# A change to a kernel

A Trainium2 kernel in Tile. Each change is traced through the code before it is run; then its result is given, and at the end why.

## The inputs

From the reference program:

~~~python
D_MODEL = 1024
BATCH = 1
SEQ = 256
DEPTH = 1
HEAD_DIM = 64
SB_HEADS = (D_MODEL // 2) // HEAD_DIM
DIFF_HEADS = (D_MODEL // 2) // (2 * HEAD_DIM)
SB_WIDTH = SB_HEADS * HEAD_DIM
DIFF_WIDTH = DIFF_HEADS * 2 * HEAD_DIM
MIX_WIDTH = SB_WIDTH + DIFF_WIDTH
IN_WIDTH = 3 * MIX_WIDTH
D_FF = -(-8 * D_MODEL // (3 * 256)) * 256
Q_BLOCK = 128
ROPE_THETA = 10000.0
NORM_EPS = 1e-6
SUBLN_EPS = 1e-5
DEPTH_2 = 2
N_Q_HEADS = 8
N_KV_HEADS = 2
Q_PER_KV = N_Q_HEADS // N_KV_HEADS
WINDOW = 128
ATTN_BLOCK = 128
ATTN_Q_WIDTH = N_Q_HEADS * HEAD_DIM
ATTN_KV_WIDTH = N_KV_HEADS * HEAD_DIM
N_RET_HEADS = 8
RET_KEY_DIM = 32
RET_VAL_DIM = 64
RET_CHUNK = 128
RET_QK_WIDTH = N_RET_HEADS * RET_KEY_DIM
RET_V_WIDTH = N_RET_HEADS * RET_VAL_DIM
D_FF_DENSE = 2816
N_EXPERTS = 8
TOP_K = 2
D_FF_EXPERT = 1408
N_DENSE_LAYERS = (DEPTH_2 + 1) // 2
N_MOE_LAYERS = DEPTH_2 // 2
IN_WIDTH_2 = sum(IN_SIZES)
DEEPNORM_ALPHA = (2 * DEPTH_2) ** 0.25
DEEPNORM_BETA = (8 * DEPTH_2) ** -0.25
def setup_inputs(seed=0):
    out = dict(first_inputs(seed))
    for name, value in second_inputs(seed + 1).items():
        if name != "x":
            out[name + "_2"] = value
    return out
def setup_inputs(seed=0):
    import zlib
    import numpy as np
    out = dict(_drawn_inputs(seed))
    spreads = {}
    factors = {'diff_q_norm_g': 4.317,
     'diff_k_norm_g': 5.42,
     'lambda_q1': 55.884,
     'lambda_k2': 2.822,
     'diff_subln_g': 4.792,
     'ffn_norm_g': 4.291,
     'ln_emb_g_2': 2.692,
     'ln_emb_b_2': 2.697,
     'b_gate_2': 52.355,
     'sink_logits_2': 61.75,
     'decay_fwd_2': 21.896,
     'decay_bwd_2': 22.016,
     'w_o_attn_2': 2.729,
     'router_b_2': 52.558}
    for name, (base, spread) in spreads.items():
        noise = np.random.default_rng([zlib.crc32(name.encode()), seed]).standard_normal(out[name].shape)
        drawn = base * np.exp(spread * noise) if base else spread * noise
        out[name] = jnp.asarray(drawn.astype(out[name].dtype))
    for name, factor in factors.items():
        out[name] = (out[name] * factor).astype(out[name].dtype)
    return out
~~~

## The kernel

This version passes the check below. Parts that the changes do not touch are left out, as marked.

~~~python
import math
from contextlib import ExitStack
import numpy as np
import concourse.bass as bass
import concourse.tile as tile
from concourse import mybir
from concourse._compat import with_exitstack
import concourse._compat as _compat
def _warn_once_fixed(msg, *args, **kwargs):
    kwargs.pop("level", None)
_compat.warn_once_per_call_stack = _warn_once_fixed
_compat.log.warn_once_per_call_stack = _warn_once_fixed
try:
    bass.log.warn_once_per_call_stack = _warn_once_fixed
except Exception:
    pass
F32 = mybir.dt.float32
F32R = mybir.dt.float32r
I32 = mybir.dt.int32
AF = mybir.ActivationFunctionType
OP = mybir.AluOpType
AX = mybir.AxisListType
P = 128
S = 256
D = 1024
KD = D // P
DFF = 2816
FFE = 1408
NE = 8
NEG = -1.0e30
ALPHA = 4.0 ** 0.25
RAW_BUFS = 4
PIECES = 6
NB4 = 7
NB2 = 16
LAM0 = 0.8 - 0.6 * math.exp(-0.3 * 0)
_C = {}
def _const_pack():
    p = np.arange(P, dtype=np.float32)[:, None]
    f = np.arange(P, dtype=np.float32)[None, :]
    cols = {}
    cols["ident"] = (p == f)
    cols["ntri"] = -(p >= f).astype(np.float32)
    cols["ones"] = np.ones((P, P))
    cols["before"] = (p < f)
    cols["sbias"] = np.where(f > p, 0.0, NEG)
    cols["zero"] = np.zeros((P, P))
    cols["sbias1"] = np.where(f > p, 0.0, NEG)
    cols["dzero"] = np.zeros((P, P))
    cols["dbias"] = np.where(f <= p, 0.0, NEG)
    cols["iota"] = np.repeat(f, P, 0)
    c = np.arange(-P, S, dtype=np.float32)[None, :]
    dist = np.abs(p - c)
    cols["adist"] = np.where(dist <= P, dist, 1.0e32)
    cols["diag_f"] = np.maximum(f - p, 0)
    cols["diag_b"] = np.maximum(p - f, 0)
    cols["mask_f"] = (f >= p)
    cols["mask_b"] = (p > f)
    cols["up1"] = np.repeat(f + 1, P, 0)
    cols["down"] = np.repeat(P - 1 - f, P, 0)
    cols["rows"] = (p // 32 == np.arange(4)[None, :])
    half = 32
    inv = (np.float32(10000.0) ** (-np.arange(half, dtype=np.float32) / np.float32(half))).astype(np.float32)
    for t in range(2):
        ang = ((np.arange(P, dtype=np.float32) + t * P)[:, None] * inv[None, :]).astype(np.float32)
        c, s = np.cos(ang), np.sin(ang)
        cols[f"cos{t}"] = c
        cols[f"nsin{t}"] = -s
        cols[f"sin{t}"] = s
    off = 0
    arrs = []
    for n, a in cols.items():
        a = np.ascontiguousarray(a, dtype=np.float32)
        _C[n] = (off, off + a.shape[1])
        off += a.shape[1]
        arrs.append(a)
    return np.concatenate(arrs, axis=1)
CONSTS = _const_pack()
class Null:
    def __getattr__(self, n):
        return self
    def __call__(self, *a, **k):
        return self
    def __getitem__(self, i):
        return self
    def __enter__(self):
        return self
    def __exit__(self, *a):
        return False
    def __gt__(self, o):
        return self
class Weights:
    def __init__(self, b, plan):
        self.b, self.plan = b, plan
        self.pieces = []
        for i, (name, r0, kt, c0, n, perm) in enumerate(plan or []):
            for k in range(0, kt, 2):
                self.pieces.append((i, k, min(2, kt - k), n, perm))
        self.raw, self.conv = {}, {}
        self.nraw = self.nconv = self.used = self.done_ = self.lag = 0
        self.left = {i: (t[2] + 1) // 2 for i, t in enumerate(plan or [])}
        self.freed = 0
        self.dry = plan is None
        self.list = []
        self.ap = None
    def want(self, name, r0, kt, c0, n, perm=False):
        if self.dry:
            self.list.append((name, r0, kt, c0, n, perm))
            return [(min(2, kt - k), Null(), Null()) for k in range(0, kt, 2)]
        out = []
        for k in range(0, kt, 2):
            i, kk, kn, nn, _ = self.pieces[self.used]
            assert (self.plan[i][:5], kk) == ((name, r0, kt, c0, n), k), (self.plan[i], name, r0, c0)
            while self.nconv <= self.used:
                self.convert()
            h, l = self.conv.pop(self.used)
            out.append((kn, h, l))
            self.used += 1
        return out
    def done(self, n=1):
        self.done_ += n
    def load(self):
        i = self.nraw
        name, r0, kt, c0, n, perm = self.plan[i]
        raw = self.b.rawp.tile([P, 4, 512], F32, name="raw")[:, :kt, :n]
        w = self.ap(name)
        self.b.nc.sync.dma_start(raw, w[r0:r0 + kt * P, c0:c0 + n].rearrange("(k p) c -> p k c", p=P))
        self.raw[i] = raw
        self.nraw += 1
    def convert(self):
        nc = self.b.nc
        i, k, kn, n, perm = self.pieces[self.nconv]
        while self.nraw <= i:
            self.load()
        src = self.raw[i][:, k:k + kn]
        hi = self.b.wh.tile([P, 2, 512], F32R, name="wh")[:, :kn, :n]
        lo = self.b.wl.tile([P, 2, 512], F32R, name="wl")[:, :kn, :n]
        if perm:
            for j in range(kn):
                s = src[:, j].rearrange("p (g i d) -> p i g d", g=2, i=4)
                h, o = (v[:, j].rearrange("p (i g d) -> p i g d", g=2, i=4) for v in (hi, lo))
                nc.scalar.activation(h, s, AF.Copy)
                nc.vector.tensor_sub(o, s, h)
        else:
            nc.scalar.activation(hi, src, AF.Copy)
            nc.vector.tensor_sub(lo, src, hi)
        self.conv[self.nconv] = (hi, lo)
        self.nconv += 1
        self.left[i] -= 1
        if not self.left[i]:
            del self.raw[i]
            self.freed += 1
    def pump(self):
        if self.dry:
            return
        while self.nconv < len(self.pieces) and self.nconv < self.lag + PIECES:
            self.convert()
        while self.nraw < len(self.plan) and self.nraw < self.freed + RAW_BUFS:
            self.load()
        self.lag = self.done_
class Build:
    def __init__(self, tc, ctx, a, out, stop=None, start=None, plan=None):
        self.tc, self.nc, self.a, self.out = tc, tc.nc, a, out
        self.stop, self.start = stop, start
        pool = lambda name, bufs, **kw: ctx.enter_context(tc.tile_pool(name=name, bufs=bufs, **kw))
        self.const = pool("const", 1)
        self.rawp = pool("raw", RAW_BUFS)
        self.wh = pool("wh", PIECES)
        self.wl = pool("wl", PIECES)
        self.act = pool("act", 1)
        self.tmp = pool("tmp", 2)
        self.small = pool("small", 2)
        self.ps = pool("ps", 8, space=bass.MemoryType.PSUM)
        self.W = Weights(self, plan)
        self.W.ap = self.weight
        self.threads = []
        self.regs = {}
    def weight(self, name):
        ap = self.a[name[0]]
        for i in name[1:]:
            if isinstance(i, str):
                if i not in self.regs:
                    t, j = self.regsrc[i]
                    self.regs[i] = self.nc.sync.value_load(t[0:1, j:j + 1], min_val=0, max_val=NE - 1)
                ap = ap[bass.ds(self.regs[i], 1)][0]
            else:
                ap = ap[i]
        return ap
    def spawn(self, g, delay=0):
        def late():
            for _ in range(delay):
                yield
            yield from g
        t = late()
        self.threads.append(t)
        return t
    def step(self):
        for t in list(self.threads):
            if next(t, "end") == "end":
                self.threads.remove(t)
    def tick(self):
        self.W.pump()
        self.step()
    def join(self, *ts):
        while any(t in self.threads for t in ts):
            self.tick()
    def join_all(self):
        while self.threads:
            self.tick()
    def _view(self, v, shape):
        if len(shape) == 2:
            v = v.rearrange("p (a b) -> p a b", a=shape[0])
        elif len(shape) == 3:
            v = v.rearrange("p (a b c) -> p a b c", a=shape[0], b=shape[1])
        return v
    def _b(self, shape, name, dt, tag, cap, bufs):
        n = 1
        for s in shape:
            n *= s
        assert n <= cap
        t = self.tmp.tile([P, cap], dt, name=name, tag=tag, bufs=bufs)
        return self._view(t[:, :n], shape)
    def b4(self, shape, name, dt=F32):
        return self._b(shape, name, dt, "b4", 1024, NB4)
    def b2(self, shape, name, dt=F32):
        return self._b(shape, name, dt, "b2", 512, NB2)
    def bank(self, shape, name="bank"):
        t = self.ps.tile([P, 512], F32, name=name, tag="bank")
        n = 1
        for s in shape:
            n *= s
        return self._view(t[:, :n], shape)
    def c(self, n, a=0, b=None):
        s, e = _C[n]
        return self.cpack[:, s + a:e if b is None else s + b]
    def xT_tiles(self, name="xT"):
        h = self.act.tile([P, KD, S], F32R, name=name + "h", tag="xTh", bufs=2)
        l = self.act.tile([P, KD, S], F32R, name=name + "l", tag="xTl", bufs=2)
        return h, l
    def nat_tiles(self, name):
        return [self.act.tile([P, D], F32, name=f"{name}{t}", tag="xnat", bufs=4) for t in range(2)]
    def mm3(self, out, xh, xl, wh, wl, start, stop):
        mm = self.nc.tensor.matmul
        mm(out, xh, wh, start=start, stop=False)
        mm(out, xh, wl, start=False, stop=False)
        mm(out, xl, wh, start=False, stop=stop)
    def nat_unit(self, ps, x, t, k0, piece, start, stop):
        kn, wh, wl = piece
        ts = slice(t * P, (t + 1) * P)
        for k in range(kn):
            self.mm3(ps, x[0][:, k0 + k, ts], x[1][:, k0 + k, ts], wh[:, k], wl[:, k],
                     start and k == 0, stop and k == kn - 1)
    def natural(self, name, c0, n, x, r0=0, kt=KD, k0=0, ps=None, start=True, stop=True, outer=False, after=None):
        if ps is None:
            ps = [self.bank([n], "nat") for _ in range(2)]
        if outer:
            ps_ = []
            for g in range(0, kt, 4):
                ps_ += self.W.want(name, r0 + g * P, min(4, kt - g), c0, n)
            for t in range(2):
                k = 0
                for p in ps_:
                    self.nat_unit(ps[t], x, t, k0 + k, p, start and k == 0, stop and k + p[0] == kt)
                    k += p[0]
                if t == 0:
                    self.tick()
                if after:
                    after(t)
            self.W.done(len(ps_))
            self.tick()
            return ps
        k = 0
        for g in range(0, kt, 4):
            for p in self.W.want(name, r0 + g * P, min(4, kt - g), c0, n):
                for t in range(2):
                    self.nat_unit(ps[t], x, t, k0 + k, p, start and k == 0, stop and k + p[0] == kt)
                k += p[0]
                self.W.done()
                self.tick()
        return ps
    def transposed(self, name, c0, n, x, perm=False):
        xh, xl = x
        nj = n // P
        ps = [self.bank([2, S], "tr") for _ in range((nj + 1) // 2)]
        mm = self.nc.tensor.matmul
        kw = dict(skip_group_check=True)
        for g in range(0, KD, 4):
            kb = g
            for kn, wh, wl in self.W.want(name, g * P, 4, c0, n, perm):
                for j in range(nj):
                    o = ps[j // 2][:, j % 2, :]
                    for k in range(kn):
                        a, b = wh[:, k, j * P:(j + 1) * P], wl[:, k, j * P:(j + 1) * P]
                        first = kb + k == 0
                        mm(o, a, xh[:, kb + k], start=first and j % 2 == 0, stop=False, **kw)
                        mm(o, a, xl[:, kb + k], start=False, stop=False, **kw)
                        mm(o, b, xh[:, kb + k], start=False, stop=(kb + k == KD - 1), **kw)
                kb += kn
                self.W.done()
                self.tick()
        return ps
    def split(self, hi, lo, src, scale=None):
        nc = self.nc
        if scale is None:
            nc.scalar.activation(hi, src, AF.Copy)
            nc.vector.tensor_sub(lo, src, hi)
        else:
            nc.scalar.activation(hi, src, AF.Copy, scale=scale)
            nc.vector.scalar_tensor_tensor(lo, src, scale, hi, op0=OP.mult, op1=OP.subtract)
    def to_T(self, x, src, t, k0=0, nk=KD, scale=None, s0=0):
        ts = slice(t * P, (t + 1) * P)
        for g in range(0, nk, 4):
            n = min(4, nk - g)
            ps = self.bank([n, P], "tp")
            for k in range(n):
                self.nc.tensor.transpose(ps[:, k], src[:, s0 + (g + k) * P:s0 + (g + k + 1) * P], self.ident)
            self.split(x[0][:, k0 + g:k0 + g + n, ts], x[1][:, k0 + g:k0 + g + n, ts], ps, scale)
    def rstd(self, out, ms, eps, n=1):
        nc = self.nc
        nc.gpsimd.tensor_scalar(out, ms, eps, None, op0=OP.add)
        nc.gpsimd.tensor_tensor(out, out, self.mhalf[:, :n], op=OP.pow)
    def vec(self, src, n=D, name="vec"):
        t = self.b4([n], name) if n > 512 else self.b2([n], name)
        self.nc.gpsimd.dma_start(t, src[None, :].to_broadcast([P, n]))
        return t
    def bcast(self, src, n, name):
        t = self.small.tile([P, n], F32, name=name, bufs=2)
        self.nc.gpsimd.dma_start(t, src[None, :].to_broadcast([P, n]))
        return t
    def rms(self, x, g):
        nc = self.nc
        ms = self.small.tile([P, 2], F32, name="ms")
# ... lines 333 to 336 left out
        rs = self.small.tile([P, 1], F32, name="rs")
# ... lines 338 to 343 left out
    def ln_stats(self, st, x, i):
        self.nc.vector.bn_stats(st[:, i], x[:, i * 512:(i + 1) * 512])
    def ln_apply(self, out, x, st, g, b):
        nc = self.nc
        mv = self.small.tile([P, 2], F32, name="lnmv")
        nc.vector.bn_aggr(mv, st)
        rs = self.small.tile([P, 1], F32, name="rs")
        self.rstd(rs, mv[:, 1:2], 1e-5)
        for i in range(2):
            sl = slice(i * 512, (i + 1) * 512)
            nc.vector.scalar_tensor_tensor(out[:, sl], x[:, sl], mv[:, 0:1], g[:, sl], op0=OP.subtract, op1=OP.mult)
        for i in range(2):
            sl = slice(i * 512, (i + 1) * 512)
            nc.vector.scalar_tensor_tensor(out[:, sl], out[:, sl], rs, b[:, sl], op0=OP.mult, op1=OP.add)
    def st(self):
        return self.small.tile([P, 2, 6], F32, name="lnst")
    def setup(self):
        nc, a = self.nc, self.a
        self.x = self.nat_tiles("x")
        for t in range(2):
            nc.sync.dma_start(self.x[t], a["x"][0, t * P:(t + 1) * P, :])
        self.ident = self.const.tile([P, P], F32, name="ident")
        nc.scalar.dma_start(self.ident, a["consts"][:, 0:P])
        self.mhalf = self.const.tile([P, 8], F32, name="mhalf")
        nc.vector.memset(self.mhalf, -0.5)
        self.nones = self.const.tile([P, P], F32, name="nones")
        nc.vector.memset(self.nones, -1.0)
        self.cpack = self.const.tile([P, CONSTS.shape[1]], F32, name="cpack")
# ... lines 372 to 429 left out
    def rotary(self):
# ... lines 431 to 434 left out
        for nm, gname, sc in (("q", "diff_q_norm_g", 0.125), ("k", "diff_k_norm_g", 1.0)):
            i = "qk".index(nm)
            nc.gpsimd.dma_start(gains[:, i], a[gname][0][None, :].to_broadcast([P, 64]))
            g = gains[:, i].rearrange("p (a b) -> p a b", a=2)
            if sc != 1.0:
                nc.gpsimd.tensor_scalar(g, g, sc, None, op0=OP.mult)
            for t in range(2):
                A, B = (tab[:, 4 * i + 2 * t + j].rearrange("p (a b) -> p a b", a=2) for j in range(2))
# ... lines 443 to 447 left out
    def lam(self):
# ... lines 449 to 453 left out
        ls = self.small.tile([1, 2], F32, name="ls", bufs=1)
# ... lines 455 to 457 left out
        le = self.small.tile([1, 2], F32, name="le", bufs=1)
        nc.scalar.activation(le, ls, AF.Exp)
        nl1 = self.small.tile([1, 1], F32, name="nl1", bufs=1)
# ... lines 461 to 463 left out
        nlam = self.small.tile([P, 1], F32, name="nlam", bufs=1)
        nc.vector.tensor_copy(nlam, nlp)
        return nlam
    def block1(self):
# ... lines 468 to 479 left out
        rot = self.rotary()
        for nm in "qk":
            dT[nm] = self.b4([4, S], "d" + nm + "T")
        tq = [self.spawn(self.diff_rope(dq[t], rot["q", t], dT["q"], t), t) for t in range(2)]
# ... lines 484 to 490 left out
        def sb_qk(dst, c0, sc):
            ps = self.transposed(w, c0, 512, xT)
            for j in range(2):
                nc.scalar.activation(dst[:, 2 * j:2 * j + 2], ps[j], AF.Copy, scale=sc)
# ... lines 495 to 526 left out
        def finish(t, acc):
            if t is None:
                if self.stop != "b1":
                    ln.extend(self.vec(a[f"ln_emb_{v}_2"]) for v in "gb")
                return
            st = self.st()
            for hf in range(2):
                sl = slice(hf * 512, (hf + 1) * 512)
                nc.vector.tensor_add(x2[t][:, sl], x1[t][:, sl], acc[hf])
                self.ln_stats(st, x2[t], hf)
            if self.stop != "b1":
                self.ln_apply(x2[t], x2[t], st, *ln)
# ... lines 539 to 541 left out
    def diff_rope(self, ps, rot, dst, t):
        nc = self.nc
        A, B = rot
        sq = self.b2([512], "dsq")
        nc.scalar.activation(sq, ps, AF.Square, scale=0.125)
        ms = self.small.tile([P, 8], F32, name="dms")
        nc.vector.tensor_reduce(ms, sq.rearrange("p (g d) -> p g d", g=8), axis=AX.X, op=OP.add)
        rs = self.small.tile([P, 8], F32, name="drs")
# ... lines 550 to 587 left out
        for r in range(2):
            cu = self.bank([384], "cu")
            mm(cu, self.c("ntri"), sp[:, r], start=True, stop=False)
            mm(cu[:, P:S], self.nones, sp[:, r, 256:384], start=False, stop=True)
            nc.vector.tensor_add(zm[:, r], zm[:, r], cu)
        yield
        nc.scalar.activation(zm, zm, AF.Exp)
        yield
        o = self.bank([S], "o")
        for r in range(2):
            hc = slice((2 * i + r) * 64, (2 * i + r + 1) * 64)
            oo = o[r * 64:(r + 1) * 64]
            mm(oo, vs[0][:, hc], zm[:, r, 0:256], start=True, stop=False)
            mm(oo[:, P:S], vs[1][:, hc], zm[:, r, 256:384], start=False, stop=True)
        self.split(mixT[0][:, i], mixT[1][:, i], o)
    def diff(self, t, dT, vd, nlam, gs, mixT):
        nc = self.nc
        mm = nc.tensor.matmul
        qT, kT = dT["q"], dT["k"]
        z0 = _C["dzero"][0]
        ke = (t + 1) * P
        nh = 512 // ke
        bias = self.cpack[:, z0 + P - t * P:z0 + 2 * P]
        E, M = [], []
        for c in range(2):
            rows = slice(c * 64, (c + 1) * 64)
            e = self.b4([4, ke], "de")
            m = self.small.tile([P, 4], F32, name="dm")
            for h0 in range(0, 4, nh):
                s = self.bank([nh, ke], "ds")
                for h in range(nh):
                    mm(s[:, h], qT[rows, h0 + h, t * P:(t + 1) * P], kT[rows, h0 + h, 0:ke],
                       start=True, stop=True)
                nc.vector.tensor_add(e[:, h0:h0 + nh], s, bias[:, None].to_broadcast([P, nh, ke]))
            nc.vector.tensor_reduce(m, e, axis=AX.X, op=OP.max, negate=True)
            yield
            l = self.small.tile([P, 4], F32, name="dl")
            for h in range(4):
                nc.scalar.activation(e[:, h], e[:, h], AF.Exp, bias=m[:, h:h + 1], accum_out=l[:, h:h + 1])
            r = self.small.tile([P, 4], F32, name="dr")
            nc.vector.reciprocal(r, l)
            if c == 1:
                nc.vector.tensor_scalar(r, r, nlam, None, op0=OP.mult)
            E.append(e)
            M.append(r)
        yield
        for h in range(4):
            nc.vector.tensor_scalar(E[1][:, h], E[1][:, h], M[1][:, h:h + 1], None, op0=OP.mult)
            nc.vector.scalar_tensor_tensor(E[0][:, h], E[0][:, h], M[0][:, h:h + 1], E[1][:, h],
                                           op0=OP.mult, op1=OP.add)
        yield
        aT = []
        for kt in range(t + 1):
            tp = self.bank([4, P], "tp")
            for h in range(4):
                nc.tensor.transpose(tp[:, h], E[0][:, h, kt * P:(kt + 1) * P], self.ident)
            at = self.b2([4, P], "daT")
            nc.scalar.activation(at, tp, AF.Copy)
            aT.append(at)
        yield
        while len(vd) < 2:
            yield
        o = self.bank([4, P], "do")
        for h in range(4):
            for kt in range(t + 1):
                mm(o[:, h], aT[kt][:, h], vd[kt][:, h * P:(h + 1) * P], start=(kt == 0 and h == 0),
                   stop=(kt == t), skip_group_check=True)
        sq = self.b2([4, P], "dsq")
        nc.scalar.activation(sq, o, AF.Square, scale=128.0 ** -0.5)
        ms = self.small.tile([P, 4], F32, name="oms")
        nc.vector.tensor_reduce(ms, sq, axis=AX.X, op=OP.add)
        rs = self.small.tile([P, 4], F32, name="ors")
        self.rstd(rs, ms, 1e-5, 4)
        yield
        n = self.b2([4, P], "dn")
        nc.vector.tensor_mul(n, o, rs[:, :, None].to_broadcast([P, 4, P]))
        nc.vector.tensor_mul(n, n, gs[:, None].to_broadcast([P, 4, P]))
        yield
        self.to_T(mixT, n.rearrange("p a b -> p (a b)"), t, 4, 4)
    def log_sigmoid(self, x, shape, name):
        nc = self.nc
        e = self.small.tile(shape, F32, name=name + "e")
        nc.scalar.activation(e, x, AF.Abs)
        nc.scalar.activation(e, e, AF.Exp, scale=-1.0)
        nc.scalar.activation(e, e, AF.Ln, bias=1.0)
        lg = self.small.tile(shape, F32, name=name)
        nc.vector.scalar_tensor_tensor(lg, x, 0.0, e, op0=OP.min, op1=OP.subtract)
        return lg
    def decays(self, l):
        nc, a = self.nc, self.a
        tab = {}
        for d, nm in (("f", "decay_fwd_2"), ("b", "decay_bwd_2")):
            x = self.bcast(a[nm][l], 8, "dec" + d)
            lg = self.log_sigmoid(x, [P, 8], "lg" + d)
            T = self.b4([8, P], "Ddiag" + d)
            for h in range(8):
                nc.scalar.activation(T[:, h], self.c("diag_" + d), AF.Exp, scale=lg[:, h:h + 1])
            nc.gpsimd.tensor_mul(T, T, self.c("mask_" + d)[:, None].to_broadcast([P, 8, P]))
            tab["diag" + d] = T
            yield
            lr = self.small.tile([P, 2], F32, name="lgr" + d)
            lj = self.small.tile([P, 4], F32, name="lgj")
            for g in range(2):
                nc.vector.scalar_tensor_tensor(lj, lg[:, 4 * g:4 * g + 4], 1.0, self.c("rows"), op0=OP.mult,
                                               op1=OP.mult, accum_out=lr[:, g:g + 1])
            T = self.b2([2, 2, P], "Doff" + d)
            for g in range(2):
                for j, nm2 in enumerate(("up1", "down")):
                    nc.scalar.activation(T[:, j, g], self.c(nm2), AF.Exp, scale=lr[:, g:g + 1])
            tab["off" + d] = T
            yield
        self.D_ = tab
    def mixer(self, l, x, finish):
        nc, a = self.nc, self.a
        self.silu_done = False
        xT = self.xT_tiles()
        self.to_T(xT, x[0], 0)
        w = ("w_in_2", l)
        yT = self.xT_tiles("yT")
        tD = self.spawn(self.decays(l), 1)
        sink = self.bcast(a["sink_logits_2"][l], 8, "sink")
        rv = []
        ps = self.natural(w, 1280, 512, xT, outer=True,
                          after=lambda t: self.to_T(xT, x[1], 1) if t == 0 else None)
        for t in range(2):
            pv = ps[t].rearrange("p (h d) -> p h d", h=8)
            mu = self.small.tile([P, 8], F32, name="rvmu")
            nc.vector.tensor_reduce(mu, pv, axis=AX.X, op=OP.add)
            nc.vector.tensor_scalar(mu, mu, -1.0 / 64.0, None, op0=OP.mult)
            v = self.b2([8, 64], "rv")
            nc.vector.tensor_add(v, pv, mu[:, :, None].to_broadcast([P, 8, 64]))
            rv.append(v)
        aq = self.b4([4, S], "aq")
        ps = self.transposed(w, 0, 512, xT, perm=True)
        for j in range(2):
            nc.scalar.activation(aq[:, 2 * j:2 * j + 2], ps[j], AF.Copy, scale=0.125)
        ps = self.transposed(w, 512, 512, xT)
        akv = self.b2([2, S], "akv")
        nc.scalar.activation(akv, ps[0], AF.Copy)
        rq = self.b2([2, S], "rq")
        nc.scalar.activation(rq, ps[1], AF.Copy)
        tw = [self.spawn(self.windowed(t, aq, akv, sink, yT), 5 * t) for t in range(2)]
        ps = self.transposed(w, 1024, 256, xT)
        rk = self.b2([2, S], "rk")
        nc.scalar.activation(rk, ps[0], AF.Copy, scale=32.0 ** -0.5)
        av = self.b2([2, P], "av")
        tp = self.bank([2, P], "tp")
        for t in range(2):
            nc.tensor.transpose(tp[:, t], akv[:, 1, t * P:(t + 1) * P], self.ident)
        nc.scalar.activation(av, tp, AF.Copy)
        self.av = av
        self.join(tD)
        sg = {}
        for i, d in enumerate("fb"):
            ps = self.natural(w, 1792 + 512 * i, 512, xT)
            for t in range(2):
                sg[d, t] = self.b2([512], "sg" + d)
                nc.scalar.activation(sg[d, t], ps[t], AF.Copy)
        tr = self.spawn(self.retention(rq, rk, rv, sg, yT))
        gate = {}
        def merge_gate(j):
            bg = self.vec(a["b_gate_2"][l, j * 512:(j + 1) * 512], 512, "bg")
            ps = self.natural(w, 2816 + 512 * j, 512, xT)
            for t in range(2):
                g = self.b2([512], "gate")
                nc.vector.tensor_add(g, ps[t], bg)
                gate[j, t] = g
        merge_gate(0)
        merge_gate(1)
        self.join(*tw)
        for d in "fb":
            for t in range(2):
                nc.scalar.activation(sg[d, t], sg[d, t], AF.Silu)
        self.silu_done = True
        mg = [self.b4([D], "mg") for _ in range(2)]
        y = yT[0][:, 0:4], yT[1][:, 0:4]
        for hf in range(2):
            for t in range(2):
                nc.scalar.activation(gate[hf, t], gate[hf, t], AF.Tanh, scale=0.5)
            ps = self.natural(("w_o_attn_2", l), hf * 512, 512, y, kt=4)
            for t in range(2):
                nc.vector.scalar_tensor_tensor(mg[t][:, hf * 512:(hf + 1) * 512], gate[hf, t], 1.0, ps[t],
                                               op0=OP.add, op1=OP.mult)
        merge_gate(2)
        merge_gate(3)
        self.join(tr)
        mT = self.xT_tiles("mT")
        y = yT[0][:, 4:8], yT[1][:, 4:8]
        def merged(hf, t, ps):
            g = gate[2 + hf, t]
            sl = slice(hf * 512, (hf + 1) * 512)
            nc.vector.scalar_tensor_tensor(g, g, 1.0, ps, op0=OP.add, op1=OP.mult)
            nc.vector.tensor_add(mg[t][:, sl], mg[t][:, sl], g)
            yield
            self.to_T(mT, mg[t], t, 4 * hf, 4, scale=0.5, s0=hf * 512)
        tm = []
        for hf in range(2):
            for t in range(2):
                nc.scalar.activation(gate[2 + hf, t], gate[2 + hf, t], AF.Tanh, scale=0.5)
            ps = self.natural(("w_o_ret_2", l), hf * 512, 512, y, kt=4)
            tm.append([self.spawn(merged(hf, t, ps[t])) for t in range(2)])
        acc = [[self.bank([512], "acc") for _ in range(2)] for _ in range(2)]
        self.join(*tm[0])
        for _ in self.down(("w_out_2", l), acc, 0, 512, [v[:, 0:4] for v in mT], True, False):
            pass
        self.join(*tm[1])
        finish(None, None)
        for t in self.down(("w_out_2", l), acc, 512, 512, [v[:, 4:8] for v in mT], False, True):
            finish(t, acc[t])
        self.tick()
    def windowed(self, t, aq, akv, sink, yT):
        nc = self.nc
        mm = nc.tensor.matmul
        dist = self.c("adist", P - t * P, P - t * P + S)
        ts = slice(t * P, (t + 1) * P)
        e = [self.b4([4, S], "we") for _ in range(2)]
        m = self.small.tile([P, 8], F32, name="wm")
        for g in range(2):
            rows = slice(g * 64, (g + 1) * 64)
            for i0 in range(0, 4, 2):
                s = self.bank([2, S], "ws")
                for i in range(2):
                    mm(s[:, i], aq[rows, i0 + i, ts], akv[rows, 0, :], start=True, stop=True)
                    slope = 2.0 ** (-8.0 * (4 * g + i0 + i + 1) / 8.0)
                    nc.vector.scalar_tensor_tensor(e[g][:, i0 + i], dist, -slope, s[:, i],
                                                   op0=OP.mult, op1=OP.add)
                yield
            nc.vector.tensor_reduce(m[:, 4 * g:4 * g + 4], e[g], axis=AX.X, op=OP.max)
        nc.vector.tensor_max(m, m, sink)
        ds = self.small.tile([P, 8], F32, name="wds")
        nc.vector.tensor_sub(ds, sink, m)
        nm = self.small.tile([P, 8], F32, name="wnm")
        nc.vector.tensor_scalar(nm, m, -1.0, None, op0=OP.mult)
        l = self.small.tile([P, 8], F32, name="wl_")
        nc.scalar.activation(ds, ds, AF.Exp)
        for h in range(8):
            eh = e[h // 4][:, h % 4]
            nc.scalar.activation(eh, eh, AF.Exp, bias=nm[:, h:h + 1], accum_out=l[:, h:h + 1])
            if h == 3:
                yield
        yield
        nc.vector.tensor_add(l, l, ds)
        r = self.small.tile([P, 8], F32, name="wr")
        nc.vector.reciprocal(r, l)
        for h in range(8):
            eh = e[h // 4][:, h % 4]
            nc.vector.tensor_scalar(eh, eh, r[:, h:h + 1], None, op0=OP.mult)
        yield
        prev = None
        def values(i, pT):
            o = self.bank([P], "wo")
            for r in range(2):
                g = (2 * i + r) // 4
                for kt in range(2):
                    mm(o[r * 64:(r + 1) * 64], self.av[:, kt, g * 64:(g + 1) * 64], pT[:, r, kt],
                       start=(kt == 0), stop=(kt == 1))
            self.split(yT[0][:, i, ts], yT[1][:, i, ts], o)
        for i in range(4):
            tp = self.bank([2, 2, P], "tp")
            for r in range(2):
                h = 2 * i + r
                for kt in range(2):
                    nc.tensor.transpose(tp[:, r, kt], e[h // 4][:, h % 4, kt * P:(kt + 1) * P], self.ident)
            pT = self.b2([2, 2, P], "wpT")
            nc.scalar.activation(pT, tp, AF.Copy)
            if prev:
                values(*prev)
            prev = (i, pT)
            yield
        values(*prev)
    def retention(self, rq, rk, rv, sg, yT):
        nc = self.nc
        mm = nc.tensor.matmul
        D_ = self.D_
        t0, t1 = slice(0, P), slice(P, S)
        off = {}
        for d, qt, kt in (("f", t1, t0), ("b", t0, t1)):
            q_, k_ = self.b2([2, P], "rqo"), self.b2([2, P], "rko")
            up, down = D_["off" + d][:, 0], D_["off" + d][:, 1]
            if d == "f":
                nc.gpsimd.tensor_mul(q_, rq[:, :, qt], up)
                nc.gpsimd.tensor_mul(k_, rk[:, :, kt], down)
            else:
                nc.gpsimd.tensor_mul(q_, rq[:, :, qt], down)
                nc.gpsimd.tensor_mul(k_, rk[:, :, kt], up)
            off[d] = (q_, k_)
        yield
        res = [self.b2([512], "rres") for _ in range(2)]
        for hg in range(2):
            y = [self.bank([2, 4, 64], "ry") for _ in range(2)]
            prev = None
            def values(h4, A, O):
                h = hg * 4 + h4
                v0, v1 = rv[0][:, h], rv[1][:, h]
                k = dict(skip_group_check=True)
                mm(y[0][:, 0, h4], A[:, 0, 0], v0, start=h4 == 0, stop=True, **k)
                mm(y[1][:, 0, h4], O[:, 0], v0, start=h4 == 0, stop=False, **k)
                mm(y[1][:, 0, h4], A[:, 0, 1], v1, start=False, stop=True, **k)
                mm(y[0][:, 1, h4], A[:, 1, 0], v0, start=False, stop=False, **k)
                mm(y[0][:, 1, h4], O[:, 1], v1, start=False, stop=True, **k)
                mm(y[1][:, 1, h4], A[:, 1, 1], v1, start=False, stop=True, **k)
            for h4 in range(4):
                h = hg * 4 + h4
                rows = slice(h4 * 32, (h4 + 1) * 32)
                z = self.bank([4, P], "rz")
                tpos = dict(tile_position=(h4 * 32, 0))
                mm(z[:, 0], rk[rows, hg, t0], rq[rows, hg, t0], start=True, stop=True, **tpos)
                mm(z[:, 1], rk[rows, hg, t1], rq[rows, hg, t1], start=True, stop=True, **tpos)
                mm(z[:, 2], off["f"][1][rows, hg], off["f"][0][rows, hg], start=True, stop=True, **tpos)
                mm(z[:, 3], off["b"][1][rows, hg], off["b"][0][rows, hg], start=True, stop=True, **tpos)
                A, O = self.b2([2, 2, P], "rA"), self.b2([2, P], "rO")
                for i, d in enumerate("fb"):
                    nc.vector.tensor_mul(A[:, i], z[:, 0:2], D_["diag" + d][:, h][:, None].to_broadcast([P, 2, P]))
                nc.scalar.activation(O, z[:, 2:4], AF.Copy)
                if prev:
                    values(*prev)
                prev = (h4, A, O)
                yield
            values(*prev)
            ms_ = []
            for t in range(2):
                sq = self.b2([8, 64], "rsq")
                yv = y[t].rearrange("p a b d -> p (a b) d")
                nc.scalar.activation(sq, yv, AF.Square, scale=0.125)
                ms = self.small.tile([P, 8], F32, name="rms_")
                nc.vector.tensor_reduce(ms, sq, axis=AX.X, op=OP.add)
                rs = self.small.tile([P, 8], F32, name="rrs")
                self.rstd(rs, ms, 1e-5, 8)
                n = self.b2([8, 64], "rn")
                nc.vector.tensor_mul(n, yv, rs[:, :, None].to_broadcast([P, 8, 64]))
                ms_.append(n)
            while not self.silu_done:
                yield
            for t in range(2):
                nf = ms_[t].rearrange("p (a b) d -> p a (b d)", a=2)
                sl = slice(hg * 256, (hg + 1) * 256)
                for i, d in enumerate("fb"):
                    nc.vector.tensor_mul(nf[:, i], nf[:, i], sg[d, t][:, sl])
                nc.vector.tensor_add(res[t][:, sl], nf[:, 0], nf[:, 1])
            yield
        for t in range(2):
            self.to_T(yT, res[t], t, 4, 4)
    def route(self, x, xT):
        nc, a = self.nc, self.a
        mm = nc.tensor.matmul
        rw, rwh, rwl = self.b2([KD, NE], "rw"), self.b2([KD, NE], "rwh", F32R), self.b2([KD, NE], "rwl", F32R)
        nc.gpsimd.dma_start(rw, a["router_w_2"][0].rearrange("(k p) e -> p k e", p=P))
        self.split(rwh, rwl, rw)
        rb = self.bcast(a["router_b_2"][0], NE, "rb")
        keep = lambda shape, name, dt=F32: self.small.tile(shape, dt, name=name, bufs=1)
        self.gate, self.rank = keep([P, 2, NE], "gate"), keep([P, 2, NE], "rank")
        sel = keep([P, 2, NE], "sel")
        iota8, iota = self.c("iota")[:, :NE], self.c("iota")
        for t in range(2):
            ps = self.bank([NE], "lg")
            for k in range(KD):
                ts = slice(t * P, (t + 1) * P)
                self.mm3(ps, xT[0][:, k, ts], xT[1][:, k, ts], rwh[:, k], rwl[:, k], k == 0, k == KD - 1)
            lg = self.small.tile([P, NE], F32, name="lgt")
            nc.vector.tensor_add(lg, ps, rb)
            v = self.small.tile([P, 8], F32, name="top")
            nc.vector.max(v, lg)
            ix = self.small.tile([P, 8], mybir.dt.uint32, name="topi")
            nc.vector.max_index(ix, v, lg)
            fx = self.small.tile([P, 2], F32, name="topf")
            nc.vector.tensor_copy(fx, ix[:, 0:2])
            e = self.small.tile([P, 4], F32, name="tope")
            nc.vector.tensor_sub(e[:, 0:1], v[:, 1:2], v[:, 0:1])
            nc.scalar.activation(e[:, 1:2], e[:, 0:1], AF.Exp)
            nc.vector.tensor_scalar(e[:, 2:3], e[:, 1:2], 1.0, None, op0=OP.add)
            nc.vector.reciprocal(e[:, 2:3], e[:, 2:3])
            nc.vector.tensor_mul(e[:, 3:4], e[:, 1:2], e[:, 2:3])
            o1 = self.small.tile([P, NE], F32, name="oh1")
            o2 = self.small.tile([P, NE], F32, name="oh2")
            nc.vector.tensor_scalar(o1, iota8, fx[:, 0:1], None, op0=OP.is_equal)
            nc.vector.tensor_scalar(o2, iota8, fx[:, 1:2], None, op0=OP.is_equal)
            nc.vector.tensor_add(sel[:, t], o1, o2)
            nc.vector.tensor_scalar(o2, o2, e[:, 3:4], None, op0=OP.mult)
            nc.vector.scalar_tensor_tensor(self.gate[:, t], o1, e[:, 2:3], o2, op0=OP.mult, op1=OP.add)
        rp = self.bank([3, NE], "rk")
        k = dict(skip_group_check=True)
        before, ones = self.c("before"), self.c("ones")
        mm(rp[:, 0], before, sel[:, 0], start=True, stop=True, **k)
        mm(rp[:, 1], ones, sel[:, 0], start=False, stop=False, **k)
        mm(rp[:, 1], before, sel[:, 1], start=False, stop=True, **k)
        mm(rp[:, 2], ones, sel[:, 0], start=False, stop=False, **k)
        mm(rp[:, 2], ones, sel[:, 1], start=False, stop=True, **k)
        nc.vector.scalar_tensor_tensor(self.rank, rp[:, 0:2], 1.0, sel, op0=OP.add, op1=OP.mult)
        nc.vector.tensor_scalar(self.rank, self.rank, -1.0, None, op0=OP.add)
        cnt = keep([P, 8], "cnt")
        nc.vector.tensor_copy(cnt, rp[:, 2])
        cs = keep([P, 8], "cs")
        c1 = keep([P, 8], "c1")
        nc.vector.tensor_copy(c1, cnt)
        nc.vector.memset(c1[:, 0:1], -1.0)
        nc.vector.max(cs, c1)
        io = keep([P, 8], "io", mybir.dt.uint32)
        nc.vector.max_index(io, cs, c1)
        hot = keep([P, 1], "hot")
        nc.vector.tensor_copy(hot, io[:, 0:1])
        ishot = keep([P, NE], "ishot")
        nc.vector.tensor_scalar(ishot, iota8, hot, None, op0=OP.is_equal)
        d = keep([P, NE], "dperm")
        nc.vector.tensor_scalar(d, iota8, -1.0, 7.0, op0=OP.mult, op1=OP.add)
        nc.vector.tensor_mul(d, d, ishot)
        nc.vector.tensor_add(d, d, iota8)
        nc.vector.tensor_copy(d[:, 7:8], hot)
        self.place = keep([P, NE], "place", I32)
        nc.vector.tensor_copy(self.place, d)
        oth = keep([P, 8], "oth")
        nc.vector.tensor_scalar(oth, ishot, -1000.0, None, op0=OP.mult)
        nc.vector.tensor_add(oth, oth, cnt)
        nc.vector.max(cs, oth)
        nc.vector.max_index(io, cs, oth)
        of = keep([P, 8], "orderf")
        nc.vector.tensor_copy(of, io)
        self.order = keep([P, 4], "order", I32)
        nc.vector.tensor_copy(self.order[:, 0:2], of[:, 0:2])
        nf = keep([P, 8], "nfull")
        nc.vector.tensor_scalar(nf, cs, 128.5, None, op0=OP.is_gt)
        no = keep([P, 1], "noverf")
        nc.vector.tensor_reduce(no, nf, axis=AX.X, op=OP.add)
        nc.vector.tensor_copy(self.order[:, 2:3], no)
# ... lines 1011 to 1014 left out
        for src, dst in ((self.rank, self.prank), (self.gate, self.pgate)):
            for t in range(2):
# ... lines 1017 to 1022 left out
                for r in range(2):
                    oh = self.small.tile([P, NE], F32, name="ohr")
# ... lines 1025 to 1034 left out
    def gather(self, cols):
# ... lines 1036 to 1055 left out
        PT = self.b2([2, S], "PT", F32R)
# ... lines 1057 to 1066 left out
        g = self.small.tile([P, 2], F32, name="gslot")
# ... lines 1068 to 1137 left out
    def combine(self, t, blks, ys, comb, first, last):
        mm = self.nc.tensor.matmul
        for hf in range(2):
            if first:
                comb[t][hf] = self.bank([512], "comb")
            for i, (_, _, PT, _) in enumerate(blks):
                for j, part in enumerate(ys[len(blks) * hf + i]):
                    mm(comb[t][hf], PT[:, t * P:(t + 1) * P], part, start=(first and i == 0 and j == 0),
                       stop=(last and i == len(blks) - 1 and j == 1), skip_group_check=True)
# ... lines 1147 to 1155 left out
        def add(t, first):
            for hf in range(2):
                sl = slice(hf * 512, (hf + 1) * 512)
                if first:
                    nc.vector.scalar_tensor_tensor(x2[t][:, sl], x[t][:, sl], ALPHA, comb[t][hf],
                                                   op0=OP.mult, op1=OP.add)
                else:
                    nc.vector.tensor_add(x2[t][:, sl], x2[t][:, sl], comb[t][hf])
# ... lines 1164 to 1166 left out
        def fetch(i):
            blk.update(zip(pairs[i], self.gather(cols(*pairs[i]))))
# ... lines 1169 to 1244 left out
        def finish(t, acc):
            if t is None:
                vecs.extend(self.vec(self.a[f"{ln}_{v}_2"][l]) for v in "gb")
                return
            st = self.st()
            for hf in range(2):
                sl = slice(hf * 512, (hf + 1) * 512)
                self.nc.vector.scalar_tensor_tensor(out[t][:, sl], x[t][:, sl], ALPHA, acc[hf],
                                                    op0=OP.mult, op1=OP.add)
                self.ln_stats(st, out[t], hf)
            self.ln_apply(out[t], out[t], st, *vecs)
        return finish
    def store(self):
        for t in range(2):
            self.nc.sync.dma_start(self.out[0, t * P:(t + 1) * P, :], self.x[t])
    def run(self):
        self.setup()
        if not self.start:
            self.block1()
        else:
            self.nc.gpsimd.dma_start(self.cpack, self.a["consts"])
        if self.stop != "b1":
            self.block2()
        self.store()
class Immediate:
    def __init__(self, b):
        self.b = b
    def want(self, name, r0, kt, c0, n):
        w = Weights(self.b, [(name, r0, kt, c0, n, False)])
        w.ap = self.b.weight
        return w.want(name, r0, kt, c0, n)
    def done(self):
        pass
def weight_plan(**kw):
    n = Null()
    b = Build(n, n, n, n, **kw)
    b.run()
    return b.W.list
@with_exitstack
def program(ctx, tc, a, out, **kw):
    Build(tc, ctx, a, out, plan=weight_plan(**kw), **kw).run()
_INS = ["x", "attn_norm_g", "w_in", "diff_q_norm_g", "diff_k_norm_g", "lambda_q1", "lambda_k1", "lambda_q2",
        "lambda_k2", "diff_subln_g", "w_o", "ffn_norm_g", "w_gate", "w_up", "w_down", "ln_emb_g_2", "ln_emb_b_2",
# ... lines 1288 to 1290 left out
def kernel(**inputs):
# ... lines 1292 to 1295 left out
    for name in _INS + ["consts"]:
        v = CONSTS if name == "consts" else np.ascontiguousarray(inputs[name])
        arrays[f"in_{name}"] = v
        args[name] = nc.dram_tensor(f"in_{name}", v.shape, mybir.dt.from_np(v.dtype), kind="ExternalInput").ap()
    out = nc.dram_tensor("out_0", (1, S, D), F32, kind="ExternalOutput").ap()
# ... lines 1301 to 1305 left out
~~~

## The check

Each version is built for the chip and then run in the instruction-level simulator with its race detector on. The run must end, and the outputs must be finite and agree with the reference within bounds. A version can fail by a data race, a semaphore race, a deadlock, NaN or inf, wrong values, a read of memory that it has not written, or a refusal by the build. The simulator fills memory that was never written with NaN and refuses most reads of bytes that still belong to an earlier tile. Tile gives a tile its slot at its first write; tiles of one tag take their slots in the order in which the code first writes them, while other ready work may be reordered; a deadlock over slots is found when the kernel is built.

## Change 1, to the kernel above

~~~diff
--- before.py
+++ after.py
@@ -30,6 +30,7 @@
 NEG = -1.0e30
 ALPHA = 4.0 ** 0.25
 RAW_BUFS = 4
+MANUAL = True
 PIECES = 6
 NB4 = 7
 NB2 = 16
@@ -171,6 +172,8 @@
         self.tmp = pool("tmp", 2)
         self.small = pool("small", 2)
         self.ps = pool("ps", 8, space=bass.MemoryType.PSUM)
+        if MANUAL:
+            ctx.enter_context(tc.manual_schedule())
         self.W = Weights(self, plan)
         self.W.ap = self.weight
         self.threads = []
~~~

### Trace

1. Hunk 1 adds the module constant `MANUAL = True`. Hunk 2 adds `ctx.enter_context(tc.manual_schedule())` in `Build.__init__`, after the pools and before `Weights`. No tile, tag, shape, index, bank or operand changes. What can change is the order in which instructions are scheduled, and hence slot reuse in tags such as `raw`, `wh`, `wl`, `b4`, `b2` and `bank`.

2. Does the dry pass break? `weight_plan` passes a `Null` as `tc` and `ctx`. `Null.__getattr__` and `__call__` return the same object, so both calls succeed. In the real pass `ctx` is the stack from `with_exitstack`. The name of `manual_schedule` gives the working reading that instructions stay in traced order. Its existence cannot be shown from the printed lines.

3. Does the order change values? Data dependencies are still tracked, and program order is one legal order of the same reads and writes. The PSUM groups keep their traced order: in `values`, `start=h4 == 0` is issued before the later columns of the same bank. Nothing here turns finite values wrong.

4. Do the weight rings need reordering? `pump` converts while `self.nconv < self.lag + PIECES`. With `lag = 0`, pieces 0 to 5 fill six slots; piece 6 waits until `lag` is at least 1, after piece 0's matmuls. `outer=True` wants four pieces ahead of `done`, below six. Raw loads obey `freed + RAW_BUFS`. In traced order every reused slot has had its last reader, so these rings close.

5. Does `b4`, with seven slots, close in `mixer`? `Ddiagf` and `Ddiagb` make 2, `aq` 3, the two `we` of t=0 5, and the two of t=1 7. `mg` comes after `self.join(*tw)`, when `aq` and all four `we` are finished. Seven suffices there.

6. Does `b2`, with sixteen slots, close? Ticks are counted from the spawn of `tw`. `transposed(w, 1024, ...)` gives ticks 1-4, and the two `sg` calls give 5-8 and 9-12. `windowed(0)` takes four score steps, three softmax steps, four `wpT` steps and a last one, so it ends on tick 12. `windowed(1)` has delay 5: scores on 6-9, softmax on 10-12, and `wpT` from 13. Thus `akv` had its last reader by tick 9. `tD` ended earlier.

7. After tick 12 the live `b2` tiles are `rv` 2, `Doff` 2, `rq`, `rk`, `av`, and `sg` 4: eleven. `tr` is then spawned, and `merge_gate(0)` writes `bg`: twelve. It is read only after the four ticks of its `natural`.

8. Tick 13: `windowed(1)` writes its first `wpT`: 13. `retention` then writes `rqo` and `rko` for f, reaching 15, after which `Dofff` is done: 14. The pair for b reaches 16, and `Doffb` ends: 15. This exactly fits.

9. Tick 14: `windowed(1)` runs first and writes the second `wpT`: 16. `values(*prev)` then finishes the first: 15. `retention` reaches its first head and writes `A`: 16. Next is `nc.scalar.activation(O, z[:, 2:4], AF.Copy)`, the first write of `rO`.

10. Can any of those sixteen be free already? `rv` is read by retention's `values` later; `rq`, `rk` and the four `off` tiles by later heads; `av` and the second `wpT` by `values` on tick 15; `sg` by its Silu; `bg` by the gate add after tick 16; `A` by `values`. The sum is 2+1+1+4+1+1+4+1+1 = 16. `res` and `gate` are unwritten and count nothing. So `O` is the seventeenth tile.

11. How does the original order live with this? The second `wpT` needs only matmuls that come later in the code but whose data are ready. A reordering scheduler can place them before the write of `O`, and the slot is released. With traced order kept, that release lies behind the instruction that needs it. No other slot can serve it, so the slot allocation cannot advance.

12. Later places: the silu wait and `merge_gate(1)` add further `b2` demand. The parts in `gather`, `expert` and `block1` are left out and are not judged.

13. Values and races close on tracked dependencies. The fault met first is the seventeenth `b2` tile in `mixer`, provided the context holds traced order strictly. The forecast is a slot deadlock found at build; the remaining doubt is how the context treats slot waits.

Verdict before the run: it deadlocks (chance of passing: 20 in 100).

### Result

The version deadlocked.

~~~text
DeadlockException: Deadlock detected!
Tile rO_3711 (needed by I-3714, InstActivation from kernel.py::904) is waiting for a slot of tag 'b2' of pool 'tmp' (bufs=16); all of that tag's slots are held by bg_3676, gate_3672, gate_3674, rA_3710, rk_3208, rko_3527, rko_3531, rq_3113, rqo_3526, rqo_3530, rv_2811, rv_2816, sgb_3493, sgb_3495, sgf_3338, sgf_3340.
Tile raw_3777 (needed by I-3778, InstDMACopy from kernel.py::128) is waiting for a slot of tag 'raw' (without tag= or offset=, a tile's tag is its name) of pool 'raw' (bufs=4); all of that tag's slots are held by raw_3439, raw_3517, raw_3594, raw_3696.
If the tiles on a line above must be live at the same time, raise bufs= for their tag or give some of them another tag.
  line 1304, in kernel: with tile.TileContext(nc) as tc:
~~~

## Trying a fix

Steps 9 and 10 name the right tile but place it too early. The message has `gate_3672`, `gate_3674` and the next `bg_3676` live, and no `av` or `wpT`: that is tick 17, retention's fourth head. Two `rv`, `rq`, `rk`, four `rqo`/`rko` and four `sg` make 12; two `gate`, `bg` and `rA_3710` make 16, so `rO_3711` is the seventeenth. `manual_schedule` set this off. The `raw_3777` line likely follows, since its converts queue behind the blocked activation. Recounted in traced order, ticks 14 to 24 reach 20: at tick 21, 12 plus four `gate`, two `rn`, two `rres`; at tick 23, 14 plus two `gate` and two `rA`/`rO` pairs. `NB2` must be 20. Four slots cost 8 KiB per partition, exactly one `raw` buffer, and `load` follows `RAW_BUFS`.

~~~diff
--- before.py
+++ after.py
@@ -30,9 +30,9 @@
 NEG = -1.0e30
 ALPHA = 4.0 ** 0.25
-RAW_BUFS = 4
+RAW_BUFS = 3
 MANUAL = True
 PIECES = 6
 NB4 = 7
-NB2 = 16
+NB2 = 20
 LAM0 = 0.8 - 0.6 * math.exp(-0.3 * 0)
 _C = {}
~~~

Twenty slots cover the counted `b2` peak of `mixer` even if every release waits for its traced place. SBUF use stays the same: 4 x 2 KiB more in `b2`, 8 KiB less in `raw`. `pump` keeps the raw ring within three, and `convert` needs only one new raw tile at a time. The risk is the left-out expert code, whose `b2`, `b4` or bank demand in traced order, or assumption of four raw slots, cannot be counted. Chance of passing: 57 in 100.

The patched version passed the check.

The run confirms that the deadlock is gone and the outputs still pass; it was not run on a chip. The patch cures the shortage and keeps `manual_schedule`, giving up one raw buffer of prefetch. The count of 20 "at tick 21" is false: the first `rn` has its last reader before the second `rres` is written, so that tick reaches 19. In traced order 20 is first reached at tick 22, with 12, four `gate`, two `rres` and one `rA`/`rO` pair. "`NB2` must be 20" is not shown either: the single held `rA_3710` suggests that `values` issued ahead of its traced place, so 20 is an upper count for `mixer`. Neither edit was tested alone. That the left-out parts fit in the new slot counts rests on the run alone. Spawning `tr` after `merge_gate(1)` is another, untested place.

## Why change 1 failed

The rule that decides is Tile's: a tile gets its slot at its first write, and a write waits until an earlier tile of the full tag has been released. Without `manual_schedule()` the scheduler could place ready readers earlier, which let sixteen slots suffice. The printed lines do not show which release it used.

On a chip. The build stops while the instructions are being ordered, so no program exists and nothing reaches a chip.

The trace in hindsight. The fault class, tag and blocked tile kind were right, but the head was wrong. Steps 6 to 11 reach `rO` through fixed order and a full `b2`.

Step 9 places it on "Tick 14", at "its first head"; the run stopped at the fourth head, on tick 17. Step 10 counts `av`, a second `wpT` and the first `bg`, none of which was held. Step 11 is false where it says that the release of the second `wpT` lies behind the blocked write and that no other slot can serve: the write at the first head was passed, since both gates were written later. Step 12 puts the demand of `merge_gate(1)` among the later places, but its `bg` was already a holder.

Step 2's reading, "instructions stay in traced order", was a guess. With only one `rA` held, `values` for the third head (`h4` = 2) had likely run although it is traced after the fourth head's `rO` write, so order seems kept per engine, not across engines. The result settles that the method exists and that slot waits still deadlock. The patched version passes with the method left in place, so the context can stay once the slots suffice.

To carry over. When a change fixes the schedule of a kernel whose tag was full only with reordering allowed, count the live tiles at each first write in traced order. In code without blocks such as `tc.If`, which are scheduled as a unit, that gives an upper count; where an engine runs ahead of the others, as this run suggests, fewer slots may do.
